# A change to a kernel

A Trainium2 kernel in Tile. Each change is traced through the code before it is run; then its result is given, and at the end why.

## The inputs

From the reference program:

~~~python
D_MODEL = 1024
BATCH = 1
SEQ = 256
DEPTH = 2
D_FF = 2816
EPS = 1e-6
NSA_HEADS = 8
NSA_KV_GROUPS = 2
HEAD_DIM = 64
NSA_WIDTH = NSA_HEADS * HEAD_DIM
KV_WIDTH = NSA_KV_GROUPS * HEAD_DIM
CMP_BLOCK = 32
CMP_STRIDE = 16
CMP_HIDDEN = 128
SLC_BLOCK = 64
RATIO = SLC_BLOCK // CMP_STRIDE
SLC_TOP_N = 16
WINDOW = 512
Q_BLOCK = 128
FORCE_BONUS = 1e4
CONV_WIDTH = 512
CONV_K = 3
IN_SIZES = (NSA_WIDTH, 3 * NSA_HEADS, KV_WIDTH, KV_WIDTH, KV_WIDTH, KV_WIDTH,
            KV_WIDTH, KV_WIDTH, CONV_WIDTH, CONV_WIDTH, CONV_WIDTH)
IN_COLS = sum(IN_SIZES)
IN_SPLITS = tuple(int(s) for s in np.cumsum(IN_SIZES)[:-1])
MIX_OUT = NSA_WIDTH + CONV_WIDTH
RWKV_HEAD = 64
RWKV_HEADS = D_MODEL // RWKV_HEAD
DECAY_LORA = 64
AAA_LORA = 64
GATE_LORA = 128
LNX_EPS = 64e-5
kernel_name = "hybrid_nsa_shortconv_rwkv7_macaron"
~~~

The reference program's inputs, by name, type and shape:

~~~text
x: float32 [1, 256, 1024]
l0_ffn1_pre_g: float32 [1024]
l0_ffn1_post_g: float32 [1024]
l0_ffn1_w_gate: float32 [1024, 2816]
l0_ffn1_w_up: float32 [1024, 2816]
l0_ffn1_w_down: float32 [2816, 1024]
l0_mix_pre_g: float32 [1024]
l0_mix_post_g: float32 [1024]
l0_w_in: float32 [1024, 2840]
l0_cmp_pe_k: float32 [32, 64]
l0_cmp_w1_k: float32 [2048, 128]
l0_cmp_w2_k: float32 [128, 64]
l0_cmp_pe_v: float32 [32, 64]
l0_cmp_w1_v: float32 [2048, 128]
l0_cmp_w2_v: float32 [128, 64]
l0_conv_w: float32 [3, 512]
l0_conv_b: float32 [512]
l0_w_out: float32 [1024, 1024]
l0_ffn2_pre_g: float32 [1024]
l0_ffn2_post_g: float32 [1024]
l0_ffn2_w_gate: float32 [1024, 2816]
l0_ffn2_w_up: float32 [1024, 2816]
l0_ffn2_w_down: float32 [2816, 1024]
l1_ffn1_pre_g: float32 [1024]
l1_ffn1_post_g: float32 [1024]
l1_ffn1_w_gate: float32 [1024, 2816]
l1_ffn1_w_up: float32 [1024, 2816]
l1_ffn1_w_down: float32 [2816, 1024]
l1_mix_pre_g: float32 [1024]
l1_mix_post_g: float32 [1024]
l1_mu: float32 [6, 1024]
l1_w_r: float32 [1024, 1024]
l1_w_k: float32 [1024, 1024]
l1_w_v: float32 [1024, 1024]
l1_w_o: float32 [1024, 1024]
l1_w0: float32 [1024]
l1_w_dec1: float32 [1024, 64]
l1_w_dec2: float32 [64, 1024]
l1_a0: float32 [1024]
l1_w_a1: float32 [1024, 64]
l1_w_a2: float32 [64, 1024]
l1_w_g1: float32 [1024, 128]
l1_w_g2: float32 [128, 1024]
l1_k_k: float32 [1024]
l1_k_a: float32 [1024]
l1_r_k: float32 [16, 64]
l1_lnx_g: float32 [1024]
l1_lnx_b: float32 [1024]
l1_ffn2_pre_g: float32 [1024]
l1_ffn2_post_g: float32 [1024]
l1_ffn2_w_gate: float32 [1024, 2816]
l1_ffn2_w_up: float32 [1024, 2816]
l1_ffn2_w_down: float32 [2816, 1024]
~~~

## The kernel

This version passes the check below. Parts that the changes do not touch are left out, as marked.

~~~python
from contextlib import ExitStack, contextmanager
from math import prod
import concourse.bass as bass
import concourse.tile as tile
from concourse import mybir
from concourse.masks import make_identity
F32 = mybir.dt.float32
F32R = mybir.dt.float32r
AF = mybir.ActivationFunctionType
ALU = mybir.AluOpType
AX = mybir.AxisListType.X
PSUM = bass.MemoryType.PSUM
P = 128
D = 1024
S = 256
# ... lines 16 to 22 left out
class Trunk:
# ... lines 24 to 29 left out
    ATT = "ffafaffafaffaaaafffaafffaafaaafaaafaafffaaafafafaffaffafffaafafafaafffaaafaaaafffffaffaafa"
    RE = 1
    VPIN = 5
    HSV = (0, 2, 3, 4, 7)
    HPIN = 1
    PRE = 14
    CA = 6
    CB = 11
    FILL = "vvvz-vvtvvvbvvvhth-vvvvtthvtvtvv-h-vv-h-"
# ... lines 39 to 45 stand in the diff
        pool = lambda name, bufs, **kw: es.enter_context(tc.tile_pool(name=name, bufs=bufs, **kw))
        self.const = pool("const", 1)
        self.nlo = 0
        self.lead = None
        self.raws = pool("raws", 4)
        self.up = pool("up", 18)
        self.bp = pool("bp", 8)
        self.xp = pool("xp", 4)
# ... lines 54 to 58 left out
        self.ident = self.const.tile([P, P], F32, name="ident")
        make_identity(self.nc, self.ident)
# ... lines 61 to 68 left out
    def bank(self):
        return self.ps_mm.tile([P, 512], F32, name="mm")
    def fbank(self):
        return self.ps_fl.tile([P, 512], F32, name="fl")
    def tbank(self):
        return self.ps_tr.tile([P, 512], F32, name="tr")
    def u(self, dt=F32):
        return self.up.tile([P, 1024], dt, name="u")
    def b8(self, dt=F32):
        return self.bp.tile([P, 2048], dt, name="b8")
    def b8k(self, dt=F32):
        return self.b8(dt)[:, :2048].rearrange("p (k s) -> p k s", s=S)
    def xn(self):
        return self.xp.tile([P, 1024], F32, name="xn")
    def sm(self, name, *shape, bufs=1):
        return self.small.tile([P] + list(shape), F32, name=name, bufs=bufs)
# ... lines 85 to 88 left out
    def pe_after(self, ins):
# ... lines 90 to 92 left out
        for i in traced[n:]:
            if i.engine == mybir.EngineType.PE:
                self.tc.add_manual_dep(i, ins.ins.name, mybir.DependencyInfo(
# ... lines 96 to 108 left out
    def paced(self, main, fill):
        for ins in main:
            step = object()
            with self.pe_after(ins) if ins is not None else ExitStack():
                step = next(fill, step)
    def packed(self):
        t = self.small.tile([P, 1296], F32, name="pk")
# ... lines 116 to 132 left out
    def gain_cols(self, name):
        nc = self.nc
        row, col, pt = self.xn()[0:KD, 0:P], self.sm("gcol", KD), self.tbank()
        nc.sync.dma_start(row, self.A[name].rearrange("(k p) -> k p", p=P))
        nc.tensor.transpose(pt[:, :KD], row, self.ident[0:KD, 0:KD])
        nc.vector.tensor_copy(col, pt[:, :KD])
        return col
    def hl_tiles(self):
        return [self.b8(F32R).rearrange("p (k i s) -> p k i s", k=4, i=2) for _ in range(2)]
    def hl(self, t, k, s=slice(0, S)):
        return tuple(t[k // 4][:, k % 4, i, s] for i in range(2))
    def norm_in(self, gname):
        hilo = []
        def start(m, first=False):
# ... lines 147 to 152 left out
            else:
                hi, lo = self.hT_split(self.pre_norm(m, g), hl, m)
                if m == 0:
                    self.held[:2] = hi.ins, lo.ins
                else:
                    self.later = [hi.ins, lo.ins, self.tail_of["pow"]]
# ... lines 159 to 165 left out
    def split(self, src, hi, lo):
        i = self.nc.scalar.activation(hi, src, AF.Copy)
        return i, self.nc.vector.tensor_sub(lo, src, hi.bitcast(F32))
    def split_u(self, src):
# ... lines 170 to 173 left out
        with ExitStack() as es:
            for i in behind:
                es.enter_context(self.tc.issue_after(i))
            return self.split_free(src)
    def split_free(self, src):
        n = src.shape[1]
        hi, lo = (self.u(F32R)[:, :n * src.shape[2]].rearrange("p (a b) -> p a b", a=n) for _ in range(2))
        self.nlo += 1
        if n == 1 and src.shape[2] == 512:
            if self.nlo % 3 == 0:
                self.nc.vector.tensor_copy(hi, src)
                self.nc.gpsimd.tensor_sub(lo, src, hi.bitcast(F32))
            else:
                self.split(src, hi, lo)
            return hi, lo
        pool = self.share and self.nlo % self.share == 0 and self.free < -4
        self.nc.scalar.activation(hi, src, AF.Copy)
        ax = 1 if n > 1 else 2
        m = src.shape[ax] // (2 if pool else 1)
        for i in range(0, src.shape[ax], m):
            c = (slice(None),) * ax + (slice(i, i + m),)
            (self.nc.gpsimd if pool else self.nc.vector).tensor_sub(lo[c], src[c], hi[c].bitcast(F32))
        return hi, lo
    def load_w(self, src, nk, pieces, transfers=1):
        raw = self.raws.tile([P, nk, src.shape[2]], F32, name="raw")
        n = nk // transfers
        for i in range(0, nk, n):
            self.nc.sync.dma_start(raw[:, i:i + n, :], src[:, i:i + n, :])
        n = nk // pieces
        out = []
        for i in range(pieces):
            hi, lo = self.split_u(raw[:, i * n:(i + 1) * n, :])
            out += [(hi[:, k, :], lo[:, k, :]) for k in range(n)]
        return out
    def cols(self, src, spans):
        raw = self.raws.tile([P, KD, sum(w for _, w in spans)], F32, name="raw")
        o = 0
        for c, w in spans:
            self.nc.sync.dma_start(raw[:, :, o:o + w], src[:, :, c:c + w])
            o += w
        return raw
    def split_cols(self, raw, c0, n):
        nk = min(KD, 1024 // n)
        out = []
        for k0 in range(0, KD, nk):
            hi, lo = self.split_u(raw[:, k0:k0 + nk, c0:c0 + n])
            out += [(hi[:, k, :], lo[:, k, :]) for k in range(nk)]
# ... lines 221 to 226 left out
    def rstd(self, ss):
        nc = self.nc
        r, r2 = self.sm("rstd", 1, bufs=8), self.sm("rstd2", 1, bufs=8)
        nc.scalar.activation(r, ss[1], AF.Identity, bias=ss[0])
        self.tail_of["pow"] = nc.gpsimd.tensor_tensor(r2, r, self.nhalf, op=ALU.pow).ins
        return r2
    def sum_in(self, ss, sq, src, scale, eps):
        s = self.sm("ss", 1, bufs=8)
        i = self.nc.scalar.activation(sq, src, AF.Square, scale=scale, accum_out=s)
        if not ss:
            e = self.sm("sse", 1, bufs=8)
            self.nc.vector.tensor_scalar(e, s, eps, None, op0=ALU.add)
            s = e
        ss.append(s)
        return i
    HALF = (slice(0, 512), slice(512, 1024))
    def pre_norm(self, m, g=None):
        nc = self.nc
        xn, xg = self.xn(), self.x[m] if g is None else self.xn()
        ss = []
        for sl in self.HALF:
            self.tail_of["sq"] = self.sum_in(ss, xn[:, sl], self.x[m][:, sl], 1.0 / 32, EPS).ins
            if g is not None:
                nc.vector.tensor_tensor(xg[:, sl], self.x[m][:, sl], g[:, sl], op=ALU.mult)
        r = self.rstd(ss)
        for sl in self.HALF:
            self.tail_of["xn"] = nc.vector.tensor_scalar(xn[:, sl], xg[:, sl], r, None, op0=ALU.mult).ins
        if m == 0 and g is not None:
            self.held, self.free = [self.tail_of[n] for n in ("sq", "xn", "pow")], 4
        return xn
    def transposed(self, src, n):
        pt = self.tbank()
        for j in range(n):
            t = self.nc.tensor.transpose(pt[:, j * P:(j + 1) * P], src[:, j * P:(j + 1) * P], self.ident)
        self.last_tr = t.ins
        return pt[:, :n * P].rearrange("p (a b) -> p a b", b=P)
    def hT_split(self, xn, t, m, g=None):
        for h in range(2):
            pt = self.transposed(xn[:, h * 512:(h + 1) * 512], 4)
            hi, lo = (t[h][:, :, i, m * P:(m + 1) * P] for i in range(2))
            if g is None:
                last = self.split(pt, hi, lo)
                continue
            for i in range(4):
                k = h * 4 + i
                self.nc.scalar.activation(hi[:, i], pt[:, i, :], AF.Copy, scale=g[:, k:k + 1])
                self.nc.vector.scalar_tensor_tensor(lo[:, i], pt[:, i, :], g[:, k:k + 1], hi[:, i].bitcast(F32),
                                                    op0=ALU.mult, op1=ALU.subtract)
        return last if g is None else None
    def post_norm(self, m, g, half):
        nc = self.nc
        c = 0.5 if half else 1.0
        t, sq, ss = self.xn(), self.xn(), []
        def take(b):
            sl = self.HALF[len(ss)]
            self.sum_in(ss, sq[:, sl], b, 1.0 / (32 * c), EPS / (c * c))
            r = self.rstd(ss) if len(ss) == 2 else None
            nc.vector.tensor_mul(t[:, sl], b, g[:, sl])
            if r is not None:
                for sl in self.HALF:
                    nc.vector.scalar_tensor_tensor(self.x[m][:, sl], t[:, sl], r, self.x[m][:, sl],
                                                   op0=ALU.mult, op1=ALU.add)
        return take
    def out_proj(self, w, a, order, split, gname, half, after, by_k=False):
# ... lines 291 to 317 left out
        for i, hh in steps:
# ... lines 319 to 356 left out
    def ffn_body(self, p, ht, after):
# ... lines 358 to 360 left out
        at = []
# ... lines 362 to 367 left out
        for j, src in enumerate((wg, wu)):
# ... lines 369 to 374 left out
        for m in range(2):
# ... lines 376 to 383 left out
            hi, lo = (t[:, 0:4, m * P:(m + 1) * P] for t in at[0])
            self.split(self.transposed(aa, 4), hi, lo)
        for kb in range(4, KF, 2):
# ... lines 387 to 391 left out
            for i in range(2):
                for raw, bank, dst in ((raws[0], self.fbank, sg), (raws[1], self.bank, aa)):
                    b, dst = bank(), dst[:, i * S:(i + 1) * S]
# ... lines 395 to 399 left out
            hi, lo = (t[:, kb % 8:kb % 8 + 2, :] for t in at[kb // 8])
            self.split(aa.rearrange("p (a b) -> p a b", b=S), hi, lo)
        for _ in self.out_proj(lambda k: wd[:, k:k + 2, :], a, list(range(KF)), 14, p + "_post_g", True, after):
# ... lines 403 to 406 left out
    def l0_body(self, ht, after):
        nc, A = self.nc, self.A
        self.share = self.SHQ
        V, T, G, SC = nc.vector, nc.tensor, nc.gpsimd, nc.scalar
        ident = self.ident
        H, NB = 8, 32
        BIG = 1e30
        pk = self.packed()
# ... lines 415 to 445 left out
        for k0 in range(0, KD, 3):
            n = min(3, KD - k0)
            hi, lo = (self.u(F32R)[:, :n * 280].rearrange("p (a b) -> p a b", a=n) for _ in range(2))
# ... lines 449 to 575 left out
        sums = [pk(3, H) for m in range(2)]
        cf = [pk(3, H) for m in range(2)]
        oa = [None, None]
        def combine(m, i, ob):
# ... lines 580 to 584 left out
            dst = oa[m][:, 0 if first else 1]
# ... lines 586 to 588 left out
        def attend(m):
# ... lines 590 to 595 left out
            nm = [self.sm("nm", H, bufs=4) for _ in range(2)]
            def scores(pieces):
                b = self.bank()
                sp = self.xn()
                s, pT = sp[:, :512], sp[:, 512:]
                for i in range(2):
                    br, h = pieces[i if m else 2 * i]
                    rows = slice(h // 4 * 64, h // 4 * 64 + 64)
                    self.mm3(b[:, i * S:(i + 1) * S], [q[rows, h % 4, m * P:(m + 1) * P] for q in qhl],
                             [k[rows, br, :] if m else k[rows, :, :P] for k in khl], True, True)
                for i, (br, h) in enumerate(pieces):
                    V.tensor_tensor_reduce(s[:, i * L:(i + 1) * L], b[:, i * L:(i + 1) * L], bias[0][:, h, S - L:],
                                           1.0, -3.0e38, ALU.add, ALU.max, nm[br][:, h:h + 1])
                h0, h1 = pieces[0][1], pieces[-1][1] + 1
                for br in sorted({br for br, _ in pieces}):
                    V.tensor_scalar(nm[br][:, h0:h1], nm[br][:, h0:h1], -1.0, None, op0=ALU.mult)
                for i, (br, h) in enumerate(pieces):
                    SC.activation(s[:, i * L:(i + 1) * L], s[:, i * L:(i + 1) * L], AF.Exp, bias=nm[br][:, h:h + 1],
                                  accum_out=sums[m][:, 1 + br, h:h + 1])
                return s, pT
            def turn(s, pT):
                SC.activation(pT.rearrange("p (a b) -> p a b", b=P), self.transposed(s, 4), AF.Copy)
            def apply(pieces, pT):
                for i, (br, h) in enumerate(pieces):
                    if br not in o:
                        o[br] = self.bank()
                    g = h // 4
                    for c in range(m + 1):
                        j = i * (m + 1) + c
                        T.matmul(o[br][:, h * 64:(h + 1) * 64], pT[:, j * P:(j + 1) * P],
# ... lines 626 to 639 left out
        def attend_cmp(m):
            sc = self.xn()[:, :H * NB].rearrange("p (h n) -> p h n", h=H)
            b = self.bank()
            for r in range(4):
                T.matmul(b[:, r * 2 * NB:(r + 1) * 2 * NB], qT[:, r, m * P:(m + 1) * P],
# ... lines 645 to 648 left out
            mx = self.sm("cmx", H, bufs=2)
            V.tensor_reduce(mx, sc, axis=AX, op=ALU.max)
            V.tensor_sub(sc, sc, mx[:, :, None].to_broadcast([P, H, NB]))
            SC.activation(sc, sc, AF.Exp)
            V.tensor_mul(sc, sc, cval[:, m:m + 1, :].to_broadcast([P, H, NB]))
            V.tensor_reduce(sums[m][:, 0, :], sc, axis=AX, op=ALU.add)
            V.tensor_scalar(sums[m][:, 0, :], sums[m][:, 0, :], 1e-30, None, op0=ALU.max)
            yield
            pT = self.xn()[:, :256]
            SC.activation(pT.rearrange("p (a b) -> p a b", b=P),
                          self.transposed(sc.rearrange("p h n -> p (h n)"), 2), AF.Copy)
            yield
            b = self.bank()
            for g in range(2):
                T.matmul(b[:, g * 256:(g + 1) * 256], pT[:, g * P:(g + 1) * P], vbd[g].rearrange("p a b -> p (a b)"),
# ... lines 664 to 666 left out
        def finish(m):
            s = (slice(None), slice(0, 4), slice(m * P, (m + 1) * P))
            self.split(self.transposed(oa[m][:, 0].rearrange("p a b -> p (a b)"), 4), mhi[s], mlo[s])
            yield
        def conv():
            for i0 in range(0, 4, 2):
                raws = [self.cols(win, [(1304 + s * 512 + i0 * P, 256)]) for s in (1, 2, 0)]
                for i in range(i0, i0 + 2):
                    cv = self.u()
                    cc, y, z = cv[:, 0:S], cv[:, S:2 * S], cv[:, 512:512 + S + 2]
                    G.memset(z[:, 0:2], 0.0)
                    for j in range(3):
                        w = self.split_cols(raws[j], (i - i0) * P, P)
                        b = self.fbank()[:, :S]
                        yield from gather(b, [(w[k], hh(k)) for k in range(KD)])
                        if j == 0:
                            SC.activation(cc, b, AF.Copy)
                        elif j == 1:
                            V.tensor_mul(z[:, 2:], b, cc)
                            SC.activation(y, z[:, 2:], AF.Identity, scale=ccol[:, i, 2:3], bias=ccol[:, i, 3:4])
                            V.scalar_tensor_tensor(y, z[:, 1:S + 1], ccol[:, i, 1:2], y, op0=ALU.mult, op1=ALU.add)
                            V.scalar_tensor_tensor(y, z[:, 0:S], ccol[:, i, 0:1], y, op0=ALU.mult, op1=ALU.add)
# ... lines 689 to 697 left out
        w1, w2, bias = {}, {}, []
        for _ in seq(queries(0), vals(0)):
# ... lines 700 to 706 left out
        for _ in seq(main, fill, mk):
# ... lines 708 to 714 left out
        for _ in seq(main, fill):
            pass
        for _ in self.out_proj(lambda k: wout[:, k:k + 2, :], a,
# ... lines 718 to 727 left out
    def l1_setup(self, st):
        nc, A = self.nc, self.A
        V, T, G = nc.vector, nc.tensor, nc.gpsimd
        st["g"] = self.gain("l1_mix_pre_g")
        rows = self.xn()
# ... lines 733 to 736 left out
        pk = st["pk"] = self.packed()
        cols = st["cols"] = pk(KD, 16)
        pt = self.tbank()
        for k in range(KD):
            T.transpose(pt[:, k * 12:k * 12 + 11], rows[0:11, k * P:(k + 1) * P], self.ident[0:11, 0:11])
        V.tensor_copy(cols[:, :, 0:11], pt[:, :96].rearrange("p (a b) -> p a b", b=12)[:, :, 0:11])
        V.tensor_scalar(cols[:, :, 12:14], cols[:, :, 6:8], 0.5, None, op0=ALU.mult)
        V.tensor_scalar(cols[:, :, 14:15], cols[:, :, 9:10], 0.5, None, op0=ALU.mult)
        V.tensor_scalar(cols[:, :, 15:16], cols[:, :, 9:10], -0.5, 1.0, op0=ALU.mult, op1=ALU.add)
# ... lines 746 to 749 left out
        for o, i in ((0, 1), (64, 4)):
            G.tensor_tensor(st["mda"][:, :, o:o + 64], st["da"][:, :, o:o + 64],
                            cols[:, :, i:i + 1].to_broadcast([P, KD, 64]), op=ALU.mult)
        st["hT"], st["xx"] = self.b8k(), self.b8k()
        st["xv"] = self.b8k()
    def l1_mixin(self, st, out, i, k, t0, n):
        self.nc.vector.scalar_tensor_tensor(out, st["xx"][:, k, t0:t0 + n], st["cols"][:, k, i:i + 1],
                                            st["hT"][:, k, t0:t0 + n], op0=ALU.mult, op1=ALU.add)
# ... lines 758 to 760 left out
    def l1_start(self, st, m):
        V, SC = self.nc.vector, self.nc.scalar
# ... lines 763 to 767 left out
        xn = self.pre_norm(m, st["g"])
        t0, t1 = max(1, m * P), (m + 1) * P
        for hh in range(2):
            ks = slice(hh * 4, hh * 4 + 4)
            pt = self.transposed(xn[:, hh * 512:(hh + 1) * 512], 4)
            SC.activation(hT[:, ks, m * P:(m + 1) * P], pt, AF.Copy)
            V.tensor_sub(xx[:, ks, t0:t1], hT[:, ks, t0 - 1:t1 - 1], hT[:, ks, t0:t1])
            if m == 0:
                V.tensor_scalar(xx[:, ks, 0:1], hT[:, ks, 0:1], -1.0, None, op0=ALU.mult)
# ... lines 777 to 781 left out
    def l1_body(self, st, after):
        nc, A = self.nc, self.A
        self.share = 3
        pk = st["pk"]
        V, T, G, SC = nc.vector, nc.tensor, nc.gpsimd, nc.scalar
        ident = self.ident
        NC, CH, C = 8, 4, 64
# ... lines 789 to 791 left out
        m4 = lambda t: t.rearrange("p (m s) -> p m s", m=CH)
        lo, hi = slice(0, 64), slice(64, 128)
        half = (lo, hi)
        ones = pk(1)
        V.memset(ones, 1.0)
        mask = pk(P)
        for ps in half:
            V.memset(mask[ps], 1.0)
            for o, op in ((0, ALU.is_gt), (64, ALU.is_ge)):
                G.affine_select(mask[ps, o:o + 64], mask[ps, o:o + 64], [[1, 64]], op, 0.0, 0, -1)
        rst = pk(CH * 65)
        V.memset(rst, 1.0)
        V.memset(rst[:, 0:CH * 65:65], 0.0)
        sel = self.small.tile([P, NC, 16], F32R, name="sel")
        sel1 = self.xn()[:, :NC * 16]
        V.memset(sel1, 0.0)
        for q in range(2):
            V.memset(sel1[half[q], q:q + 127:18], 1.0)
        SC.activation(sel, sel1.rearrange("p (c h) -> p c h", h=16), AF.Copy)
        hid, hg = pk(S), pk(S)
        vmean = pk(2, 16)
        def lora_da(m):
            b = self.bank()[:, :P]
            s = slice(m * P, (m + 1) * P)
            for k in range(KD):
                T.matmul(b, st["da"][:, k, :], hT[:, k, s], start=k == 0, stop=False)
            for k in range(KD):
                T.matmul(b, st["mda"][:, k, :], xx[:, k, s], start=False, stop=k == KD - 1)
            SC.activation(hid[lo, s], b[lo], AF.Tanh)
            SC.activation(hid[hi, s], b[hi], AF.Copy)
        VT, ZV = [], []
        def values(hh, m):
            if len(VT) == hh:
                VT.append(self.gains.tile([P, 2, 512], F32, name="gain"))
            b = self.bank()
            for k in range(KD):
                if k % 4 == 0 and (hh, k // 4) not in st["vraw"]:
                    self.l1_vraw(st, hh, k // 4)
                T.matmul(b, st["xv"][:, k, m * P:(m + 1) * P], st["vraw"][hh, k // 4][:, k % 4, :],
                         start=k == 0, stop=k == KD - 1)
# ... lines 832 to 856 stand in the diff
                for _ in g:
                    pass
# ... lines 859 to 865 stand in the diff
        lora_da(0)
        v = values(0, 0)
        for i in range(KD + 1):
            with self.tc.issue_after(self.last_tr) if i >= self.VPIN and self.last_tr is not None else ExitStack():
                next(v, None)
        lora_da(1)
        g1 = self.u().rearrange("p (k f) -> p k f", k=KD)
        nc.sync.dma_start(g1, self.kview("l1_w_g1"))
# ... lines 874 to 882 left out
        nc.sync.dma_start(lw2[lo, 0, :], A["l1_w_dec2"])
        nc.sync.dma_start(lw2[hi, 0, :], A["l1_w_a2"])
        nc.sync.dma_start(wg2, A["l1_w_g2"])
        def mixed(i):
            for hh in range(2):
                t = self.xn().rearrange("p (a b) -> p a b", b=S)
# ... lines 889 to 891 left out
        def xsplit(i):
            out = []
            for t in mixed(i):
                h_, l_ = self.split_u(t)
                out += [(h_[:, j, :], l_[:, j, :]) for j in range(4)]
            return out
        def sblock(ws, x):
            b = self.bank()
# ... lines 900 to 904 left out
        def mixes():
            for k in range(KD):
                if k % 4 == 0:
                    t = self.xn().rearrange("p (a b) -> p a b", b=S)
                self.l1_mixin(st, t[:, k % 4, :], 2, k, 0, S)
                if k % 4 == 3:
                    h_, l_ = self.split_u(t)
                    xk.extend((h_[:, j, :], l_[:, j, :]) for j in range(4))
# ... lines 913 to 920 left out
        for c in range(NC):
            b = sblock(rw.pop(c), xr)
            SC.activation(KR(c)[:, :, 64:128], m4(b), AF.Copy)
            for n in range(c + 1, min(c + 1 + self.RE, NC)):
# ... lines 925 to 933 left out
        gk = [self.b8()[:, :2048].rearrange("p (c j s) -> p c j s", c=4, j=CH) for _ in range(2)]
        self.share = 0
        ff = pk(NC, CH)
        hs = self.tbank()
        dt = self.gains.tile([P, 1024], F32, name="gain")
        dt4 = dt.rearrange("p (t j h) -> p t j h", j=2, h=16)
        AM = []
        def kstep(c, kw):
            pa, pb = self.xn(), self.xn()
# ... lines 943 to 947 left out
            cs = slice(c * P, (c + 1) * P)
            for ps, dst, o in ((lo, cz4[:, :, 1:], W0), (hi, m4(ta), A0)):
                b = self.fbank()
                T.matmul(b[:, :S], lw2[ps, 0, cs], hid[ps, :], start=True, stop=True)
                SC.activation(dst, m4(b[:, :S]), AF.Tanh, scale=0.5, bias=col(o))
            G.memset(cz4[:, :, 0:1], 0.0)
            G.tensor_scalar(cz4[:, :, 1:], cz4[:, :, 1:], 0.5, 0.5, op0=ALU.mult, op1=ALU.add)
            V.tensor_tensor_scan(cz, rst, cz, 0.0, ALU.mult, ALU.add)
            SC.activation(m4(ep), cz4[:, :, 1:], AF.Exp, scale=KAPPA)
            SC.activation(cz, cz, AF.Exp, scale=-KAPPA)
            G.tensor_scalar(ff[:, c, :], cz4[:, :, 64], 1.0, None, op0=ALU.mult)
            G.tensor_scalar(ku, ta, col(KA), col(KB), op0=ALU.mult, op1=ALU.add)
            V.scalar_tensor_tensor(ta, ta, 1.0, ep, op0=ALU.add, op1=ALU.mult)
            b = sblock(kw, xk)
            SC.activation(kr, b, AF.Copy, scale=col(KK))
            SC.activation(sp[:, :S], b, AF.Square, scale=col(KK))
            V.tensor_mul(ku, b, ku)
            kap, r = KR(c)[:, :, 0:64], KR(c)[:, :, 64:128]
            V.tensor_mul(kap, m4(kr), cz4[:, :, 0:64])
            V.tensor_mul(r, r, cz4[:, :, 1:])
            V.scalar_tensor_tensor(BK(c)[:, :, 0:64], m4(kr), 0.5, m4(ta), op0=ALU.mult, op1=ALU.mult)
            G.tensor_tensor(BK(c)[:, :, 64:128], m4(ku), m4(ep), op=ALU.mult)
            V.scalar_tensor_tensor(m4(sp[:, S:]), r, col(RK), BK(c)[:, :, 64:128], op0=ALU.mult, op1=ALU.mult)
            return sp
        hsp = self.b8(F32R).rearrange("p (a b s) -> p a b s", a=2, b=2)
        def head_sums(c):
            for i in range(2):
                t = T.matmul(hs[0:16, :], sel[:, c, :], hsp[:, c % 2, i], start=c + i == 0, stop=c + i == NC)
            return t.ins
        def head_split(c, sp):
            for o in (0, S):
                h_, l_ = (hsp[:, c % 2, i, o:o + S] for i in range(2))
                SC.activation(h_, sp[:, o:o + S], AF.Copy)
                (V if c in self.HSV else G).tensor_sub(l_, sp[:, o:o + S], h_.bitcast(F32))
        def gram(c):
            t = self.u().rearrange("p (q j s) -> p q j s", q=2, j=CH)
# ... lines 984 to 991 stand in the diff
                for h_ in range(2):
# ... lines 993 to 999 stand in the diff
                        else:
                            V.tensor_copy(dst, src)
        for c in range(NC):
            if c % 2 == 0:
                raw = self.cols(wk, [(c * P, 2 * P)])
            sp = kstep(c, self.split_cols(raw, (c % 2) * P, P))
            if c:
                gram(c - 1)
                head_sums(c - 1)
            head_split(c, sp)
            if c >= 6:
                self.l1_vraw(st, 0, c - 6)
        gram(NC - 1)
        last_hs = head_sums(NC - 1)
# ... lines 1014 to 1020 stand in the diff
        for j in range(2):
            T.transpose(pt[:, j * 16:j * 16 + 16], t16[0:16, j * P:(j + 1) * P], ident[0:16, 0:16])
        V.tensor_scalar(rnc, pt[:, 0:32], 1e-12, None, op0=ALU.max)
        V.reciprocal(rnc, rnc)
# ... lines 1025 to 1031 stand in the diff
            SC.activation(bon, b[:, 0:32].rearrange("p (m h) -> p m h", m=2), AF.Copy)
            yield
        XT, X1 = [], []
        def base():
            li, xi = self.xn(), self.xn()
            SC.activation(xi, ones.to_broadcast([P, 1024]), AF.Copy, scale=0.0)
            V.memset(xi[:, 0:1024:33], 1.0)
            V.transpose(li, dt)
            rni = pk(32)
            V.transpose(rni, rnc)
            l3 = li.rearrange("p (i j) -> p i j", j=32)
            V.tensor_mul(l3, l3, rni[:, :, None].to_broadcast([P, 32, 32]))
            x3 = xi.rearrange("p (i j) -> p i j", j=32)
            tm = self.xn()
            groups = ((V, 0, self.CA, 0), (V, self.CA, self.CB, 320), (G, self.CB, 32, 640))
            for j in range(31):
                n = 31 - j
                act = [(e, c0, min(j + 1, c1) - c0, tm[:, o:]) for e, c0, c1, o in groups if c0 <= j]
                act = [(e, x3[:, j + 1:, c0:c0 + w], x3[:, j:j + 1, c0:c0 + w].to_broadcast([P, n, w]),
                        l3[:, j + 1:, j:j + 1].to_broadcast([P, n, w]),
                        t[:, :n * w].rearrange("p (a b) -> p a b", b=w)) for e, c0, w, t in act]
                for e, _, row, col, t in act:
                    e.tensor_tensor(t, col, row, op=ALU.mult)
                ins = [e.tensor_tensor(x, x, t, op=ALU.subtract) for e, x, _, _, t in act]
                yield ins[0]
            xt, xs = self.u(), self.u()
            V.transpose(xs.rearrange("p (j h) -> p j h", h=32), xi.rearrange("p (i j) -> p j i", j=32))
            V.transpose(xt, xi)
            xc.extend([xs, xt.rearrange("p (t h) -> p h t", h=32)])
# ... lines 1061 to 1093 stand in the diff
            for j in range(CH - 1):
                t = self.u().rearrange("p (c d) -> p c d", c=NC)
                tok.append(t)
                for hf in range(2):
# ... lines 1098 to 1104 stand in the diff
            b = self.bank()[:, :S]
            for k in range(KD):
                T.matmul(b, g1[:, k, :], xg[:, k, :], start=k == 0, stop=k == KD - 1)
                if k % 2:
                    yield
            SC.activation(hg, b, AF.Tanh, scale=0.5)
            G.tensor_scalar(hg, hg, 0.5, 0.5, op0=ALU.mult, op1=ALU.add)
            yield
        def gates():
            for m in range(2):
                LG[m] = self.u()
                for hh in range(2):
                    b = self.fbank()
                    sl = slice(hh * 512, (hh + 1) * 512)
                    T.matmul(b, hg[:, m * P:(m + 1) * P], wg2[:, sl], start=True, stop=True)
                    if hh:
                        SC.activation(LG[m][:, sl], b, AF.Copy)
# ... lines 1122 to 1124 left out
        def affine(m):
            if not lnx:
                lnx.append(self.raws.tile([P, 2, 1024], F32, name="raw"))
# ... lines 1128 to 1130 left out
            QG[m] = qg
            for hh in range(2):
                sl = slice(hh * 512, (hh + 1) * 512)
                G.tensor_tensor(qg[:, sl].rearrange("p (h d) -> p h d", d=64),
                                VT[hh][:, m, :].rearrange("p (h d) -> p h d", d=64),
                                bon[:, m, hh * 8:hh * 8 + 8, None].to_broadcast([P, 8, 64]), op=ALU.mult)
                G.tensor_tensor(qg[:, sl], qg[:, sl], lnx[0][:, 1, sl], op=ALU.add)
                yield
# ... lines 1139 to 1178 stand in the diff
                    b = self.tbank()[:, :256].rearrange("p (c i) -> p c i", c=4)
                    for c in range(4 * h, 4 * h + 4):
# ... lines 1181 to 1220 stand in the diff
            V.tensor_mul(t, r, r)
            V.scalar_tensor_tensor(t, t, -0.5, v, op0=ALU.mult, op1=ALU.mult)
# ... lines 1223 to 1238 stand in the diff
            for h in range(2):
                sl = slice(h * 512, h * 512 + 512)
                e = G if (m, h) in self.HP else V
                e.tensor_tensor(y[:, sl], y[:, sl], LG[m][:, sl], op=ALU.mult)
                e.tensor_tensor(y[:, sl], y[:, sl], QG[m][:, sl], op=ALU.add)
            yield
            self.hT_split(y, mx, m)
            yield
        def seq(*gens):
            for g in gens:
                yield from g
# ... lines 1250 to 1258 stand in the diff
            for p in self.FILL:
                if p in parts:
                    next(parts[p])
                yield
        fill = fill()
        for i in range(self.PRE):
            with self.tc.issue_after(last_hs) if i >= self.HPIN else ExitStack():
                next(fill)
# ... lines 1267 to 1269 left out
        def late(g, first=0):
            E = mybir.EngineType
            for _ in range(first):
                next(g)
                yield
            for _ in iter(int, 1):
                with self.behind(E.DVE), self.behind(E.Activation), self.behind(E.Pool):
                    if next(g, g) is g:
                        return
# ... lines 1279 to 1285 stand in the diff
        parts |= {str(j): chain(j) for j in range(CH)}
        parts |= {"abcd"[j]: late(chunk_norm(j), 2) for j in range(CH)}
        parts |= dict(x=x64(0), y=x64(1), s=late(spread1()), e=late(parts["v"]), p=late(head_out(0)), q=head_out(1),
                      A=late(affine(0)), B=late(affine(1)), o=late(out))
        with self.pe_in_order():
            for p in self.TAIL:
                if p == "/":
                    self.share = 2
# ... lines 1294 to 1298 left out
def build(tc, A, stages):
    with ExitStack() as es:
# ... lines 1301 to 1310 left out
        for i, (_, body) in enumerate(parts):
# ... lines 1312 to 1330 left out
~~~

## The check

Each version is built for the chip and then run in the instruction-level simulator with its race detector on. The run must end, and the outputs must be finite and agree with the reference within bounds. A version can fail by a data race, a semaphore race, a deadlock, NaN or inf, wrong values, a read of memory that it has not written, or a refusal by the build. The simulator fills memory that was never written with NaN and refuses most reads of bytes that still belong to an earlier tile. Tile gives a tile its slot at its first write; tiles of one tag take their slots in the order in which the code first writes them, while other ready work may be reordered; a deadlock over slots is found when the kernel is built. The race detector takes semaphore waits and drains, with what follows from them, as order. Queue order serves between TensorE's matmuls and transposes, except in the row-tile case below; on another engine it does not order a compute instruction's write after an earlier compute instruction's read, whatever the distance. It also counts as data races, when nothing orders them, two engines on one PSUM bank and 32-partition quadrant, reads included; two matmuls from different row tiles of one tiling mode into one bank and quadrant; and two Pool instructions in which different Q7 cores both read or both write the same 16 partitions, the cores being counted from each operand's start partition. A wait on an engine's compute instruction covers its earlier compute instructions. Most reads of SBUF or PSUM bytes last written under another tensor's name are refused, padding included.

## Change 1, to the kernel above

~~~diff
--- before.py
+++ after.py
@@ -39,7 +39,6 @@
     TAIL = ("vvvgvz0xxvxx0A00gAggsB0eA000aAy1a1y1a1aa1yBy11b1bb2B22b2B2b222ocpocc33cc33p3d/3dooddodqooo"
             "ooooooq")
     WIDE = (1, 3)
-    MA = ()
     HP = ((1, 0),)
     def __init__(self, tc, A, es):
         self.tc, self.nc, self.A = tc, tc.nc, A
@@ -832,25 +831,27 @@
                 yield
             b3, v3 = (t.rearrange("p (h d) -> p h d", d=64) for t in (b, VT[hh][:, m, :]))
             vm = vmean[:, m, hh * 8:hh * 8 + 8]
-            z3 = lambda j: ZV[m][hi, j, hh * 8:hh * 8 + 8, :]
-            bc = lambda j: vm[half[j], :, None].to_broadcast([64, 8, 64])
+            z3 = lambda j, q: ZV[m][half[1 - q], j, hh * 8 + q:hh * 8 + 8:2, :]
+            bc = lambda j, q: vm[half[j], q:8:2, None].to_broadcast([64, 4, 64])
+            jq = [(j, q) for j in range(2) for q in range(2)]
             if hh * m:
                 SC.activation(VT[hh][:, m, :], b, AF.Copy)
                 V.tensor_reduce(vm, b3, axis=AX, op=ALU.add)
                 V.tensor_scalar(vm, vm, -1.0 / 64, None, op0=ALU.mult)
-                for j in range(2):
-                    V.tensor_add(z3(j), v3[half[j]], bc(j))
+                for j, q in jq:
+                    V.tensor_add(z3(j, q), v3[half[j], q:8:2], bc(j, q))
                 yield
                 return
             for h in range(8):
                 SC.activation(v3[:, h], b3[:, h], AF.Copy, accum_out=vm[:, h:h + 1])
             SC.activation(vm, vm, AF.Copy, scale=-1.0 / 64)
-            for j in range(2):
+            for j, q in jq:
                 if hh + m:
-                    for h in range(8):
-                        SC.activation(z3(j)[:, h], v3[half[j], h], AF.Identity, bias=vm[half[j], h:h + 1])
+                    for h in range(4):
+                        i = 2 * h + q
+                        SC.activation(z3(j, q)[:, h], v3[half[j], i], AF.Identity, bias=vm[half[j], i:i + 1])
                 else:
-                    G.tensor_tensor(z3(j), v3[half[j]], bc(j), op=ALU.add)
+                    G.tensor_tensor(z3(j, q), v3[half[j], q:8:2], bc(j, q), op=ALU.add)
             yield
         def run(*gens):
             for g in gens:
@@ -859,7 +860,8 @@
         kr_ = [self.b8()[:, :2048].rearrange("p (c j s) -> p c j s", c=4, j=CH) for _ in range(2)]
         def zv_tile():
             ZV.append(self.b8()[:, :2048].rearrange("p (j h d) -> p j h d", j=2, h=16))
-            G.memset(ZV[-1][lo], 0.0)
+            for q in range(2):
+                G.memset(ZV[-1].rearrange("p j (c q) d -> p (j c) q d", q=2)[half[q], :, q], 0.0)
         zv_tile()
         BK = lambda c: gk[c // 4][:, c % 4]
         KR = lambda c: kr_[c // 4][:, c % 4]
@@ -984,8 +986,10 @@
             AM.append(t)
             b = [self.bank().rearrange("p (j s) -> p j s", j=CH) for _ in range(2)]
             for j in range(CH):
-                for q in range(2):
-                    T.matmul(b[q][:, j, :], BK(c)[half[q], j, :], KR(c)[half[q], j, :], start=True, stop=True)
+                T.matmul(b[0][:, j, :], BK(c)[lo, j, :], KR(c)[lo, j, :], start=True, stop=True)
+                for s in range(2):
+                    T.matmul(b[1][half[1 - s], j, :], BK(c)[hi, j, s * 64:s * 64 + 64], KR(c)[hi, j, :],
+                             start=True, stop=True)
             for q in range(2):
                 V.tensor_mul(t[:, q], b[q], mask[:, None, :].to_broadcast([P, CH, P]))
             for g in range(2):
@@ -993,7 +997,8 @@
                     s = slice(h_ * 32, h_ * 32 + 32)
                     d = slice(g * 64 + h_ * 32, g * 64 + h_ * 32 + 32)
                     for q in range(2):
-                        src = t[s, q, 2 * g:2 * g + 2, s].rearrange("p j t -> p t j")
+                        r = slice(q * 64 + h_ * 32, q * 64 + h_ * 32 + 32)
+                        src = t[r, q, 2 * g:2 * g + 2, s].rearrange("p j t -> p t j")
                         dst = dt4[d, :, :, 2 * c + q]
                         if q:
                             SC.activation(dst, src, AF.Copy)
@@ -1014,7 +1019,7 @@
         zv_tile()
         t16 = self.xn()[:, :512]
         rnc, bon = pk(32), pk(2, 16)
-        rn = pk(CH, 16)
+        rn = pk(CH, NC)
         V.tensor_copy(t16[0:16, :S].rearrange("p (j g t) -> p g j t", g=2, j=2),
                       hs[0:16, :S].rearrange("p (g j t) -> p g j t", g=2, j=2))
         pt = self.tbank()
@@ -1025,7 +1030,9 @@
         def bonus():
             SC.activation(t16[0:16, S:], hs[0:16, S:], AF.Copy)
             for g in range(2):
-                SC.activation(rn[lo, 2 * g:2 * g + 2, :], rnc[half[g]].rearrange("p (j h) -> p j h", j=2), AF.Copy)
+                for q in range(2):
+                    SC.activation(rn[half[q], 2 * g:2 * g + 2, :],
+                                  rnc[half[g]].rearrange("p (j c q) -> p j c q", j=2, q=2)[:, :, :, q], AF.Copy)
             b = self.bank()
             for m in range(2):
                 T.transpose(b[:, m * 16:m * 16 + 16], t16[0:16, S + m * P:S + (m + 1) * P], ident[0:16, 0:16])
@@ -1061,33 +1068,37 @@
             yield spread(0)
         xc = []
         def spread(g):
-            xs, xt = xc
-            x1 = xs
-            if g:
-                x1 = self.xn()
-                SC.activation(x1[0:32, :], xs[64:96, :], AF.Copy)
-            X1.append(x1[0:32, :].rearrange("p (j h) -> p h j", h=32))
-            SC.activation(XT[g][0:32, :, 0:32], xt[g * 64:g * 64 + 32], AF.Copy)
-            return V.tensor_copy(XT[g][32:64, :, 32:64], xt[g * 64 + 32:g * 64 + 64])
+            xs, xt = (t.rearrange("p (j c q) t -> p j c q t", j=2, q=2)
+                      for t in (xc[0].rearrange("p (t h) -> p h t", h=32), xc[1]))
+            x1 = self.xn().rearrange("p (j c t) -> p j c t", j=2, c=16)[:, :, :NC]
+            far = slice(64 - g * 64, 96 - g * 64)
+            SC.activation(x1[far], xs[g * 64:g * 64 + 32, :, :, 1 - g], AF.Copy)
+            own = xs[g * 64:g * 64 + 32, :, :, g]
+            X1.append((own, x1[far]) if g == 0 else (x1[far], own))
+            for q in range(2):
+                SC.activation(XT[g][q * 64:q * 64 + 32, :, :, 0:32], xt[g * 64:g * 64 + 32, :, :, q], AF.Copy)
+            for q in range(2):
+                ins = V.tensor_copy(XT[g][q * 64 + 32:q * 64 + 64, :, :, 32:64], xt[g * 64 + 32:g * 64 + 64, :, :, q])
+            return ins
         def x64(g):
-            mid = slice(32, 64)
-            tt = self.xn()[mid].rearrange("p (j h s) -> p j h s", j=2, s=32)
+            top = [slice(q * 64, q * 64 + 32) for q in range(2)]
+            mid = [slice(q * 64 + 32, q * 64 + 64) for q in range(2)]
+            tt = self.xn()[:, :512].rearrange("p (j c s) -> p j c s", j=2, s=32)
             for j in range(2):
-                b = self.tbank()[mid].rearrange("p (h s) -> p h s", s=32)
-                for h in range(16):
-                    T.matmul(b[:, h, :], AM[h // 2][0:32, h % 2, 2 * g + j, 32:64], X1[g][:, j * 16 + h, :],
-                             start=True, stop=True)
-                ins = V.tensor_mul(tt[:, j], b, rn[mid, 2 * g + j, :, None].to_broadcast([32, 16, 32]))
+                b = self.tbank()[:, :256].rearrange("p (c s) -> p c s", s=32)
+                for c in range(NC):
+                    for q in range(2):
+                        T.matmul(b[half[q], c, :], AM[c][top[q], q, 2 * g + j, 0:64], X1[g][q][:, j, c, :],
+                                 start=True, stop=True)
+                ins = V.tensor_mul(tt[:, j], b, rn[:, 2 * g + j, :, None].to_broadcast([P, NC, 32]))
                 yield ins
             for j in range(2):
-                b = self.tbank()[0:32].rearrange("p (h s) -> p h s", s=32)
-                for h in range(16):
-                    T.matmul(b[:, h, :], tt[:, j, h, :], XT[g][mid, j * 16 + h, 32:64], start=True, stop=True)
-                dst = XT[g][0:32, j * 16:j * 16 + 16, 32:64]
-                if g:
-                    SC.activation(dst, b, AF.Copy, scale=-1.0)
-                else:
-                    V.tensor_scalar(dst, b, -1.0, None, op0=ALU.mult)
+                b = self.tbank()[:, :256].rearrange("p (c s) -> p c s", s=32)
+                for c in range(NC):
+                    for q in range(2):
+                        T.matmul(b[top[q], c, :], tt[mid[q], j, c, :], XT[g][mid[q], j, c, 32:64], start=True, stop=True)
+                V.tensor_scalar(XT[g][top[0], j, :, 32:64], b[top[0]], -1.0, None, op0=ALU.mult)
+                SC.activation(XT[g][top[1], j, :, 32:64], b[top[1]], AF.Copy, scale=-1.0)
                 yield
         tok = []
         def tokens():
@@ -1098,7 +1109,10 @@
                     b = self.tbank().rearrange("p (c d) -> p c d", c=4)
                     for i in range(4):
                         T.transpose(b[:, i, :], BK(hf * 4 + i)[:, j, :], ident)
-                    SC.activation(t[:, hf * 4:hf * 4 + 4, :], b, AF.Copy)
+                    cs = slice(hf * 4, hf * 4 + 4)
+                    SC.activation(t[:, cs, 0:64], b[:, :, 0:64], AF.Copy)
+                    for r in range(2):
+                        SC.activation(t[half[r], cs, 64:128], b[half[1 - r], :, 64:128], AF.Copy)
                     yield
         LG, QG, lnx = {}, {}, []
         def gate_in():
@@ -1139,40 +1153,40 @@
                 G.tensor_tensor(qg[:, sl], qg[:, sl], lg[:, sl], op=ALU.mult)
                 G.tensor_tensor(lg[:, sl], lg[:, sl], lnx[0][:, 0, sl], op=ALU.mult)
                 yield
-        state = self.u().rearrange("p (q c i) -> p q c i", q=2, c=NC)
-        for q in range(2):
-            G.memset(state[half[1 - q], q], 0.0)
+        state = self.u()[:, :512].rearrange("p (c i) -> p c i", c=NC)
         YB = {}
         def chain(j):
             m, jj = j // 2, j % 2
             zv = lambda c, q: ZV[m][:, jj, 2 * c + q, :]
             u = self.xn()
-            u4 = u.rearrange("p (c q i) -> p c q i", q=2, i=64)
-            ffb = lambda ps, cs: ff[ps, cs, j:j + 1].to_broadcast([ps.stop - ps.start, cs.stop - cs.start, 64])
-            hd = [slice(8 * h, 8 * h + 8) for h in range(2)]
+            u3 = u[:, :512].rearrange("p (c i) -> p c i", c=NC)
+            ffb = lambda cs: ff[:, cs, j:j + 1].to_broadcast([P, cs.stop - cs.start, 64])
             ch = [slice(4 * h, 4 * h + 4) for h in range(2)]
-            kb = YB[j] = [self.bank().rearrange("p (c q i) -> p c q i", c=4, q=2) for _ in range(2)]
-            if j:
-                for c in range(NC):
-                    T.matmul(kb[c // 4][:, c % 4], KR(c)[:, j, :], state[:, :, c, :], start=c % 4 == 0, stop=False)
+            cq = [[(c, q) for c in range(4 * h, 4 * h + 4) for q in range(2)] for h in range(2)]
+            kb = YB[j] = [self.bank().rearrange("p (x c i) -> p c x i", c=4, x=2) for _ in range(2)]
             for h in range(2):
-                for c in range(4 * h, 4 * h + 4):
-                    for q in range(2):
-                        T.matmul(kb[h][lo, c % 4, q, :], AM[c][:, q, j, 0:64], zv(c, q),
-                                 start=not j and c % 4 + q == 0, stop=c % 4 + q == 4)
-                V.scalar_tensor_tensor(u4[lo, ch[h]], kb[h][lo], -1.0,
-                                       rn[lo, j, hd[h], None].to_broadcast([64, 8, 64]).rearrange("p (c q) i -> p c q i", q=2),
-                                       op0=ALU.mult, op1=ALU.mult)
+                for c, q in cq[h]:
+                    T.matmul(kb[h][half[q], c % 4, 0, :], AM[c][:, q, j, 0:64], zv(c, q), start=c % 4 == 0,
+                             stop=not j and c % 4 == 3)
+            for h in range(2):
+                for c, q in cq[h] if j else ():
+                    T.matmul(kb[h][half[q], c % 4, 0, :], KR(c)[half[q], j, 0:64], state[half[q], c, :],
+                             start=False, stop=c % 4 == 3)
+                V.scalar_tensor_tensor(u3[:, ch[h]], kb[h][:, :, 0, :], -1.0,
+                                       rn[:, j, ch[h], None].to_broadcast([P, 4, 64]), op0=ALU.mult, op1=ALU.mult)
                 yield
             if 0 < j < CH - 1:
                 sf = self.xn()[:, :512].rearrange("p (c i) -> p c i", c=NC)
-                for q in range(2):
-                    G.tensor_tensor(sf[half[q]], state[half[q], q], ffb(half[q], slice(0, NC)), op=ALU.mult)
+                G.tensor_tensor(sf, state, ffb(slice(0, NC)), op=ALU.mult)
             for h in range(2):
-                b = (self.fbank() if j < 2 else self.tbank())[lo].rearrange("p (c i) -> p c i", c=8)
-                for n in range(8 * h, 8 * h + 8):
-                    T.matmul(b[:, n % 8, :], XT[m][lo, jj * 16 + n, :], u4[lo, n // 2, n % 2, :], start=True, stop=True)
-                SC.activation(ZV[m][lo, jj, hd[h], :], b, AF.Copy)
+                b = (self.fbank() if j < 2 else self.tbank())[:, :256].rearrange("p (c i) -> p c i", c=4)
+                for c, q in cq[h]:
+                    T.matmul(b[half[q], c % 4, :], XT[m][half[q], jj, c, :], u3[half[q], c, :], start=True, stop=True)
+                SC.activation(ZV[m][lo, jj, 8 * h:8 * h + 8:2, :], b[lo], AF.Copy)
+                SC.activation(ZV[m][hi, jj, 8 * h + 1:8 * h + 8:2, :], b[hi], AF.Copy)
+                for c, q in cq[h] if j else ():
+                    T.matmul(kb[h][half[1 - q], c % 4, 1, :], KR(c)[half[q], j, 64:128], state[half[q], c, :],
+                             start=c % 4 == 0, stop=False)
                 yield
             if j < CH - 1:
                 for h in range(2):
@@ -1181,40 +1195,36 @@
                         for q in range(2):
                             T.matmul(b[half[q], c % 4, :], tok[j][:, c, q * 64:q * 64 + 64], zv(c, q), start=True, stop=True)
                     if j:
-                        t = u[:, h * 512:h * 512 + 256].rearrange("p (c i) -> p c i", c=4)
-                        V.tensor_mul(t, b, ffb(slice(0, P), ch[h]))
-                    for q in range(2):
-                        ps = half[q]
-                        dst = state[ps, q, ch[h]]
-                        if j:
-                            V.tensor_add(dst, sf[ps, ch[h]], t[ps])
-                        else:
-                            V.tensor_mul(dst, b[ps], ffb(ps, ch[h]))
+                        t = u[:, 512 + h * 256:768 + h * 256].rearrange("p (c i) -> p c i", c=4)
+                        V.tensor_mul(t, b, ffb(ch[h]))
+                        V.tensor_add(state[:, ch[h]], sf[:, ch[h]], t)
+                    else:
+                        V.tensor_mul(state[:, ch[h]], b, ffb(ch[h]))
                     yield
             for h in range(2):
-                for c in range(4 * h, 4 * h + 4):
-                    for q in range(2):
-                        T.matmul(kb[h][hi, c % 4, q, :], AM[c][:, q, j, 64:128], zv(c, q),
-                                 start=not j and c % 4 + q == 0, stop=c % 4 + q == 4)
+                for c, q in cq[h]:
+                    T.matmul(kb[h][half[1 - q], c % 4, 1, :], AM[c][:, q, j, 64:128], zv(c, q),
+                             start=not j and c % 4 == 0, stop=c % 4 == 3)
                 yield
         mx, ys = [], {}
+        sq = self.b8()
         def chunk_norm(j):
             m, jj = j // 2, j % 2
             if m not in ys:
                 ys[m] = self.xn()
-            var, rs = self.sm("var", 16, bufs=2), self.sm("rs", 16, bufs=2)
+            v, r = self.sm("var", NC, bufs=2), self.sm("rs", NC, bufs=2)
             for h in range(2):
                 if j in self.WIDE:
-                    y2 = ys[m][hi, h * 512:h * 512 + 512]
-                    SC.activation(y2.rearrange("p (c q i) -> p c q i", c=4, q=2), YB[j][h][hi], AF.Square, scale=0.125)
-                    V.tensor_reduce(var[hi, h * 8:h * 8 + 8], y2.rearrange("p (n i) -> p n i", i=64), axis=AX, op=ALU.add)
+                    y2 = sq[:, h * 256:h * 256 + 256].rearrange("p (c i) -> p c i", c=4)
+                    SC.activation(y2, YB[j][h][:, :, 1, :], AF.Square, scale=0.125)
+                    V.tensor_reduce(v[:, h * 4:h * 4 + 4], y2, axis=AX, op=ALU.add)
                     yield
                     continue
-                for n in range(8):
-                    SC.activation(ys[m][hi, n * 64:n * 64 + 64], YB[j][h][hi, n // 2, n % 2, :], AF.Square, scale=0.125,
-                                  accum_out=var[hi, h * 8 + n:h * 8 + n + 1])
-                yield
-            v, r, t = var[hi], rs[hi], self.sm("root", 16, bufs=2)[hi]
+                for c in range(4):
+                    SC.activation(sq[:, 512 + c * 64:576 + c * 64], YB[j][h][:, c, 1, :], AF.Square, scale=0.125,
+                                  accum_out=v[:, h * 4 + c:h * 4 + c + 1])
+                yield
+            t = self.sm("root", NC, bufs=2)
             V.tensor_scalar(v, v, 64e-5, None, op0=ALU.add)
             SC.activation(t, v, AF.Sqrt)
             V.reciprocal(r, t)
@@ -1223,16 +1233,10 @@
             V.scalar_tensor_tensor(r, t, 1.5, r, op0=ALU.add, op1=ALU.mult)
             yield
             for h in range(2):
-                hd = slice(8 * h, 8 * h + 8)
-                if (j, h) in self.MA:
-                    for n in range(8):
-                        SC.activation(ys[m][half[jj], h * 512 + n * 64:h * 512 + n * 64 + 64], YB[j][h][hi, n // 2, n % 2, :],
-                                      AF.Copy, scale=rs[hi, h * 8 + n:h * 8 + n + 1])
-                    yield
-                    continue
-                V.tensor_mul(ys[m][half[jj], h * 512:h * 512 + 512].rearrange("p (n i) -> p n i", i=64),
-                             YB[j][h][hi].rearrange("p c q i -> p (c q) i"),
-                             rs[hi, hd, None].to_broadcast([64, 8, 64]))
+                y4 = ys[m][half[jj], h * 512:h * 512 + 512].rearrange("p (c q i) -> p c q i", c=4, q=2)
+                for q in range(2):
+                    V.tensor_mul(y4[:, :, q, :], YB[j][h][half[1 - q], :, 1, :],
+                                 r[half[1 - q], h * 4:h * 4 + 4, None].to_broadcast([64, 4, 64]))
                 yield
         def head_out(m):
             y = ys[m]
@@ -1250,9 +1254,12 @@
         def a(k, m):
             return self.hl(mx, k, slice(m * P, (m + 1) * P))
         def zeros():
-            for _ in range(2):
-                XT.append(self.b8()[:, :2048].rearrange("p (h t) -> p h t", t=64))
-                SC.activation(XT[-1][32:64, :, 0:32], ones[32:64, :, None].to_broadcast([32, 32, 32]), AF.Copy, scale=0.0)
+            t = self.b8()
+            for g in range(2):
+                XT.append(t[:, g * 1024:g * 1024 + 1024].rearrange("p (j c t) -> p j c t", j=2, c=NC))
+                for r in (slice(32, 64), slice(96, 128)):
+                    SC.activation(XT[g].rearrange("p j c t -> p (j c) t")[r, :, 0:32],
+                                  ones[r, :, None].to_broadcast([32, 16, 32]), AF.Copy, scale=0.0)
                 yield
         parts = dict(b=bonus(), t=tokens(), v=seq(values(0, 1), values(1, 0), values(1, 1)), h=gate_in(), z=zeros(), g=gates())
         def fill():
@@ -1279,7 +1286,7 @@
                 yield
         def spread1():
             spread(1)
-            SC.activation(self.sm("root", 16, bufs=2)[:, 0:1], ones, AF.Sqrt)
+            SC.activation(self.sm("root", NC, bufs=2)[:, 0:1], ones, AF.Sqrt)
             yield
         mx.extend(self.hl_tiles())
         out = self.out_proj(lambda k: wo[:, k:k + 2, :], a, list(range(KD)), 0, "l1_mix_post_g", False, after, True)
~~~

### Trace

1. The diff, hunk by hunk.
   - `MA` is dropped.
   - `values`: `z3` places V rows at `half[1 - q]`, with heads strided by 2.
   - `zv_tile`: two Pool memsets.
   - `gram`: `b[1]` is built from swapped column halves, and `dt4` is fed from rows `r`.
   - `rn` becomes [P,4,8], filled by four ScalarE copies.
   - `spread` and `x64` handle both halves. `X1` is a pair, `XT` is (j,c,t), and one more `xn` tile is used.
   - `tokens` copies the odd-head columns row-swapped.
   - `state` becomes [P,8,64] and its memsets go.
   - `chain`: `kb` is (c,x,i), with K=64 matmuls on `KR` and `state`.
   - `chunk_norm`: full-width statistics, with scratch `sq` on tag `b8`.
   - `zeros`: one `b8` tile for both `XT`. `spread1`: "root" has width 8.

2. Do the rows of the contraction agree? For q=0, Z is in lo and V in hi. For q=1, `z3` writes V to `half[0]` and the memset zeroes `half[1]`. In `gram`, q=1, s=0 sends BK columns 0:64 to `half[1]` and s=1 sends 64:128 to lo. So AM rows in hi pair with Z and rows in lo with V. The mask is generated alike for both halves, so the swap does not alter it. In `tokens`, `t[half[r], cs, 64:128]` takes `b[half[1 - r]]`, the same swap. All three agree.

3. Values by index. With j=1, q=1, h=3: i=7, input `v3[hi, 7]`, bias `vm[hi, 7:8]`, output ZV lo, head hh*8+7. The VectorE form has inputs `v3[half[j]]` and `vm[half[j]]`, which start in one quadrant. The memset view merges j (step 1024) with c (8 × 128 = 1024), so it is regular. Even heads in lo and odd heads in hi cover exactly the Z places, and the V places are the complement. Every ZV byte is written before a K=128 read.

4. `dt4`: r for q=1, h_=1 is 96:128, and columns `s` are 32:64. These are kappa rows in hi, as step 2 requires. `rn`: `rnc` columns are (j,c,q), giving [64,2,8] into [64,2,8]. Partition `half[q]` holds 64 tokens of heads with parity q, and all 128 partitions are filled for every chunk.

5. `spread`: for g=0, own is `xs[0:32, ..., 0]` and far is 64:96, filled from q=1, so `X1[0]` lies at (0:32, 64:96). For g=1, far is 0:32 from q=0 and own is 64:96 with q=1. Both match `top[q]`, where the AM operand starts. The `x1` view is 2·16·32 = 1024 with c cut to 8, and only written parts are read. `XT` is 2·8·64 = 1024 columns per g. Its lower-left block at rows 32:64 and 96:128 comes from `zeros`, the diagonals from `spread`, and the off-diagonal from `x64`. No part stays NaN.

6. `x64`: does `V.tensor_mul(tt[:, j], b, ...)` read unwritten PSUM? The lhsT is `AM[c][top[q], q, ..., 0:64]`, so M=64 and all 128 partitions of 256 columns are written. The rows in `top` are finite filler, while `mid` carries columns 32:64 as before. The second product reads rows 32 and 96 and writes quadrants 0 and 2, and only those are read. The Trainium skill (TensorE) gives tile positions at 0/32/64/96, so row 96 is legal. In both products the two row tiles write different quadrants. The VectorE and ScalarE reads are in quadrants 0 and 2, so they do not collide.

7. `gram` banks: `b[0]` takes only lo rows and `b[1]` only hi rows, so no row tiles mix in a bank.

8. `chain` banks, j=1, h=0. AM (K=128) writes x=0 to `half[q]`. `KR(c)[half[q], j, 0:64]` then adds lo rows to quadrants 0,1 and hi rows to 2,3. Later `KR(c)[half[q], j, 64:128]` sends hi rows to quadrants 0,1 of the same bank. Are two row tiles unordered there? `V.scalar_tensor_tensor(u3...)` reads that bank after the first set, and the XT matmuls read `u3`, so TensorE waits on VectorE before the second set. That wait covers the first set. For h=1 the same chain holds through its own `u3` half. Within one set the quadrants are disjoint.

9. K=128 products and K=64 products do meet in one quadrant with only queue order, both AM then KR and KR then AM. These are different tiling modes, and the check names row tiles of one mode. The skill's PSUM page also words the collision for "one tiling mode", and its TensorE page says matmuls complete in program order. This closes, though with less margin than the rest.

10. Bits: c%4==0 with start clears quadrants 0,1 for q=0 and 2,3 for q=1, before any later column is written. For j>0 the x=1 start clears the bits of x=0 too, but x=0 is complete and read, and its data stays. For c=1..3 at x=1 the bits are clear, so KR overwrites and AM adds. For j=0, AM alone starts at c%4==0. At the last chunk, j=3, the same pattern runs and no state is updated.

11. State: j=0 writes all of `state[:, ch[h]]` before j=1 reads it, so the removed memsets are not needed. For j=1 and 2, `sf` is the full product and `t` is in `u` columns 512:1024, disjoint from `u3`. The x=1 KR products are issued before the update, so they use the old state.

12. `chunk_norm`: outputs of head q sit in `half[1-q]`. `y4[:, :, q, :]` reads `YB` and `r` both at `half[1 - q]`, shape [64,4,64], into `half[jj]`. Variance columns h*4+c are all filled before `tensor_scalar`. `sq` uses columns 0:512 or 512:768.

13. Slots of `b8`: `kr_` 2, `gk` 2, ZV 2, XT 1, `xv` 1 make eight. `xv` ends with the last `values`, and `sq` is first written at the first "a". The `hl` tiles then need two, and `gk` is done after the six "t" steps of FILL. Afterwards the total is 2+2+1+1+2 = 8, as with two XT tiles before.

14. Slots of `xn`: `t16`, `li`, `xi`, `tm` fill four. The new `x1` of g=0 takes one that `bonus` or `base` has ended, and its readers do not wait on a later tile. Then `x1`(1), `tt`(1), `u`(1), `sf`(1) fill four. `ys[0]` is now first written at the fourth "a", after two "y" steps have ended `x1`(1). No cycle appears. The out_proj body is left out, but its demand is unchanged.

15. Pool: the memset of ZV hi runs on cores 0-3, counted from partition 64. It and the later z3 writes touch different bytes of hi (odd and even heads). `sf` is now full width, as is the write of `ff`. No same-byte conflict is seen.

16. The layout swap is consistent at every reader, and no slot cycle or unwritten read was found. The riskiest new access is the second KR set into `kb[h]` from the opposite row tile. It is closed by the VectorE read into `u3`, on which the XT matmuls wait. The mixed K=128/K=64 accumulation leaves some doubt. The forecast is a pass.

Verdict before the run: it passes the check (chance of passing: 77 in 100).

### Result

The version passed the check. It also gave the right result on a Trainium2 chip.

## Why change 1 passed

A near version failed with a data race:

~~~text
PsumBankConflict: PSUM bank conflict (core 0): PE WRITE(tr_7529) and the earlier PE WRITE(tr_7529) both use PSUM bank 7, partitions 0-31, and nothing orders them: the earlier instruction is PE instruction #4298 and engine PE is only synchronized with PE instructions through #4290. PSUM collision: two Tensor Engine matmuls from different row tiles (stationary operands at SBUF partitions 0 and 64, tiling mode 64x128) write the same PSUM bank quadrant (partitions 0-127 and 0-63) without ordering. The PE array runs different row tiles of one tiling mode concurrently; on trn2 this is NRT error 1004 (PSUM_COLLISION) at 4 or more fp32 columns per matmul and silently wrong sums at 1-2 columns.
[cut]
~~~

From that version to this one (the hunks that bear on the fault; 3 others are left out):

~~~diff
--- before.py
+++ after.py
@@ -1107,9 +1109,9 @@
                     b = self.tbank().rearrange("p (c d) -> p c d", c=4)
                     for i in range(4):
-                        bk = BK(hf * 4 + i)[:, j, :]
-                        T.transpose(b[:, i, 0:64], bk[lo], ident[lo, 0:64])
-                        T.transpose(b[lo, i, 64:128], bk[hi, 64:128], ident[hi, 64:128])
-                        T.matmul(b[hi, i, 64:128], bk[hi, 0:64], ident[hi, 64:128], start=True, stop=True)
-                    SC.activation(t[:, hf * 4:hf * 4 + 4, :], b, AF.Copy)
+                        T.transpose(b[:, i, :], BK(hf * 4 + i)[:, j, :], ident)
+                    cs = slice(hf * 4, hf * 4 + 4)
+                    SC.activation(t[:, cs, 0:64], b[:, :, 0:64], AF.Copy)
+                    for r in range(2):
+                        SC.activation(t[half[r], cs, 64:128], b[half[1 - r], :, 64:128], AF.Copy)
                     yield
         LG, QG, lnx = {}, {}, []
@@ -1165,10 +1167,10 @@
             for h in range(2):
                 for c, q in cq[h]:
-                    T.matmul(kb[h][half[q], c % 4, 0, :], AM[c][half[1 - q], q, j, 0:64], zv(c, q)[half[1 - q]],
-                             start=c % 4 == 0, stop=False)
+                    T.matmul(kb[h][half[q], c % 4, 0, :], AM[c][:, q, j, 0:64], zv(c, q), start=c % 4 == 0,
+                             stop=not j and c % 4 == 3)
             for h in range(2):
                 for c, q in cq[h] if j else ():
                     T.matmul(kb[h][half[q], c % 4, 0, :], KR(c)[half[q], j, 0:64], state[half[q], c, :],
-                             start=False, stop=False)
+                             start=False, stop=c % 4 == 3)
                 V.scalar_tensor_tensor(u3[:, ch[h]], kb[h][:, :, 0, :], -1.0,
                                        rn[:, j, ch[h], None].to_broadcast([P, 4, 64]), op0=ALU.mult, op1=ALU.mult)
~~~

The rule comes from the message and the skill's PSUM page: two matmuls from different row tiles of one tiling mode must not write one PSUM bank and quadrant unordered. The easiest place to break it is wherever odd heads must change halves.

In `tokens` the passing version uses `T.transpose(b[:, i, :], BK(hf * 4 + i)[:, j, :], ident)`, one 128-row tile. It swaps afterwards with `t[half[r], cs, 64:128], b[half[1 - r], :, 64:128]` on ScalarE.

The near version swapped on the array. `bk[lo]` wrote partitions 0-127 of `b`, and `bk[hi, 64:128]` wrote `b[lo]`, 0-63, with no wait between. That matches the message: a `tr` tile, operands at 0 and 64, partitions 0-127 and 0-63. Which `i` is not named.

The near `chain` had a like pair: AM rows `half[1 - q]` and then KR rows `half[q]`, both into `kb[h][half[q]]`. Its own failure was not run. The passing AM product has K=128, another tiling mode. The remaining opposite pair, the KR products for x=0 and x=1, is separated by the VectorE write of `u3`, which the XT matmuls need before the x=1 set.

In `gram`, `b[1]` takes only hi rows. In `x64` the row tiles write different quadrants.

The trace in hindsight. The forecast was right. Step 8 decided it, with steps 6 and 7 covering the row tiles of `x64` and `gram`, and step 9 the mixed K=128 and K=64 products. Recounted: `ZV` view 8 × 128 = 1024, six "t" steps in `FILL`, two "y" before the fourth "a", `b8` at 2+2+1+1+2 = 8.

Step 2 checks `tokens` for the row swap only; its bank, where the near version failed, is not examined. Step 15 tests bytes, while the Pool rule speaks of 16 partitions and cores. Steps 13 and 14 rest partly on left-out lines: the run of `FILL` past its first 14 steps and the body of `out_proj`.

The result settles the slot doubts and, in simulator and on the chip, step 9's mixed K=128 and K=64 accumulation.

To carry over. When a change splits or swaps matmul or transpose operands by partition half, list for each PSUM bank and quadrant the row tiles that write it, and find the wait between any two of one tiling mode. Transposes through the array count as such writes.
